# Conv phase: paired column-tiled za projection, full-height rate matmul, and a new order of logits, rates and gate tanh work on TensorE and ScalarE

A Trainium2 kernel in raw Bass, reviewed for correctness before it was run.

## The reference

~~~python
import math
import jax, jax.numpy as jnp
from jax import lax
import numpy as np
D_MODEL = 1024
BATCH = 1
SEQ = 512
DEPTH = 1
DEC_BATCH = 1
DEC_SEQ = 2048
PAST_LEN = 128
D_PLE = 256
RW_HEADS = 8
RW_HEAD_DIM = 64
RW_WIDTH = RW_HEADS * RW_HEAD_DIM
W_LORA = 64
A_LORA = 64
RW_CONV_COLS = 3 * RW_WIDTH + 2 * W_LORA + A_LORA
DA_HEADS = 4
DA_QK_DIM = 64
DA_V_DIM = 2 * DA_QK_DIM
DA_WIDTH = DA_HEADS * DA_V_DIM
MIX_WIDTH = RW_WIDTH + DA_WIDTH
IN_COLS = RW_CONV_COLS + RW_WIDTH + 4 * DA_WIDTH
CONV_WIDTH = 3
Q_BLOCK = 128
NORM_EPS = 1e-6
LN_X_EPS = 64e-5
KK_EPS = 1e-12
ALIBI_MAX_BIAS = 8.0
kernel_name = 'hybrid_rwkv7_diffattn_encoder'
def rmsnorm(x, g, eps=NORM_EPS):
    xf = x.astype(jnp.float32)
    y = xf * lax.rsqrt(jnp.mean(xf * xf, axis=-1, keepdims=True) + eps)
    return (y * g.astype(jnp.float32)).astype(x.dtype)
def centred_conv(x, w, b):
    pad = CONV_WIDTH // 2
    S = x.shape[1]
    xp = jnp.pad(x, ((0, 0), (pad, pad), (0, 0)))
    out = b
    for i in range(CONV_WIDTH):
        out = out + xp[:, i:i + S] * w[i]
    return out
def both_dirs(t):
    tm = jnp.moveaxis(t, 1, 0)
    return jnp.stack([tm, tm[::-1]], axis=1)
def rwkv7_mixer(c, w0, w_up, a0, a_up, k_k, k_a, r_k, ln_g, ln_b):
    f32 = jnp.float32
    B, S, _ = c.shape
    H, N = RW_HEADS, RW_HEAD_DIM
    o = 3 * RW_WIDTH
    r = c[..., :RW_WIDTH].astype(f32).reshape(B, S, H, N)
    k = c[..., RW_WIDTH:2 * RW_WIDTH].astype(f32).reshape(B, S, H, N)
    v = c[..., 2 * RW_WIDTH:o].astype(f32).reshape(B, S, H, N)
    zw = c[..., o:o + 2 * W_LORA].astype(f32).reshape(B, S, 2, W_LORA)
    za = c[..., o + 2 * W_LORA:].astype(f32)
    w_logit = w0.astype(f32) + jnp.einsum('bsdr,drc->bsdc', jnp.tanh(zw), w_up.astype(f32))
    decay = jnp.exp(-jnp.exp(-jax.nn.softplus(-w_logit) - 0.5)).reshape(B, S, 2, H, N)
    a = jax.nn.sigmoid(a0.astype(f32) + za @ a_up.astype(f32)).reshape(B, S, H, N)
    kk = k * k_k.astype(f32).reshape(H, N)
    kk = kk * lax.rsqrt(jnp.sum(kk * kk, axis=-1, keepdims=True) + KK_EPS)
    k = k * (1.0 + (a - 1.0) * k_a.astype(f32).reshape(H, N))
    dtm = jnp.moveaxis(decay, 1, 0)
    w_s = jnp.stack([dtm[:, :, 0], dtm[::-1, :, 1]], axis=1)
    xs = (both_dirs(r), w_s, both_dirs(k), both_dirs(v), both_dirs(-kk), both_dirs(kk * a))
    def step(state, inp):
        r_t, w_t, k_t, v_t, a_t, b_t = inp
        sa = jnp.einsum('dbhij,dbhj->dbhi', state, a_t)
        state = (state * w_t[..., None, :] + sa[..., :, None] * b_t[..., None, :]
                 + v_t[..., :, None] * k_t[..., None, :])
        y_t = jnp.einsum('dbhij,dbhj->dbhi', state, r_t)
        return state, y_t
    state0 = jnp.zeros((2, B, H, N, N), f32)
    _, ys = lax.scan(step, state0, xs)
    y = jnp.moveaxis(ys[:, 0] + ys[::-1, 1], 0, 1)
    mu = jnp.mean(y, axis=-1, keepdims=True)
    var = jnp.mean(jnp.square(y - mu), axis=-1, keepdims=True)
    y = ((y - mu) * lax.rsqrt(var + LN_X_EPS) * ln_g.astype(f32).reshape(H, N)
         + ln_b.astype(f32).reshape(H, N))
    bonus = jnp.sum(r * k * r_k.astype(f32), axis=-1, keepdims=True) * v
    return (y + bonus).reshape(B, S, RW_WIDTH)
def diff_attention_mixer(q, k, v, q_norm, k_norm, lam_vec, subln, lam_init):
    f32 = jnp.float32
    B, S, _ = q.shape
    H, d, dv = DA_HEADS, DA_QK_DIM, DA_V_DIM
    q = rmsnorm(q.reshape(B, S, H, 2, d), q_norm) * (d ** -0.5)
    k = rmsnorm(k.reshape(B, S, H, 2, d), k_norm)
    v = v.reshape(B, S, H, dv)
    lv = lam_vec.astype(f32)
    lam = jnp.exp(jnp.sum(lv[0] * lv[1])) - jnp.exp(jnp.sum(lv[2] * lv[3])) + lam_init
    slopes = 2.0 ** (-ALIBI_MAX_BIAS * jnp.arange(1, H + 1, dtype=f32) / H)
    nb = S // Q_BLOCK
    q_blocks = jnp.moveaxis(q.reshape(B, nb, Q_BLOCK, H, 2, d), 1, 0)
    starts = jnp.arange(nb, dtype=jnp.int32) * Q_BLOCK
    kpos = jnp.arange(S, dtype=jnp.int32)
    def attend(args):
        qb, q0 = args
        s = jnp.einsum('bqhmd,bkhmd->bhmqk', qb, k, preferred_element_type=f32)
        qpos = q0 + jnp.arange(Q_BLOCK, dtype=jnp.int32)
        dist = jnp.abs(qpos[:, None] - kpos[None, :]).astype(f32)
        s = s - slopes[None, :, None, None, None] * dist
        pr = jax.nn.softmax(s, axis=-1)
        att = pr[:, :, 0] - lam * pr[:, :, 1]
        return jnp.einsum('bhqk,bkhe->bqhe', att.astype(v.dtype), v)
    o = lax.map(attend, (q_blocks, starts))
    o = jnp.moveaxis(o, 0, 1).reshape(B, S, H, dv)
    o = rmsnorm(o, subln) * (1.0 - lam_init)
    return o.reshape(B, S, DA_WIDTH)
def hybrid_layer(h, p_i, lam_init, prm):
    u = rmsnorm(h, prm['norm_pre'])
    proj = u @ prm['w_in']
    o0 = RW_CONV_COLS
    o1 = o0 + RW_WIDTH
    o2 = o1 + DA_WIDTH
    o3 = o2 + DA_WIDTH
    o4 = o3 + DA_WIDTH
    c = centred_conv(proj[..., :o0], prm['rw_conv_w'], prm['rw_conv_b'])
    y_rw = rwkv7_mixer(c, prm['rw_w0'], prm['rw_w_up'], prm['rw_a0'], prm['rw_a_up'],
                       prm['rw_k_k'], prm['rw_k_a'], prm['rw_r_k'], prm['rw_ln_g'], prm['rw_ln_b'])
    y_rw = y_rw.astype(h.dtype) * jax.nn.silu(proj[..., o0:o1])
    y_da = diff_attention_mixer(proj[..., o1:o2], proj[..., o2:o3], proj[..., o3:o4],
                                prm['da_q_norm'], prm['da_k_norm'], prm['da_lambda'],
                                prm['da_subln'], lam_init)
    y_da = y_da.astype(h.dtype) * jax.nn.silu(proj[..., o4:])
    h = h + jnp.concatenate([y_rw, y_da], axis=-1) @ prm['w_out']
    e = rmsnorm(p_i @ prm['ple_proj'], prm['ple_norm'])
    gate = jax.nn.sigmoid(h @ prm['ple_gate_w'] + prm['ple_gate_b'])
    return h + gate * e
def run_trunk(x, p, params):
    h = x
    for i in range(DEPTH):
        prm = {name: arr[i] for name, arr in params.items()}
        lam_init = 0.8 - 0.6 * math.exp(-0.3 * i)
        h = hybrid_layer(h, p[i], lam_init, prm)
    return h
def setup_inputs(seed: int = 0) -> dict:
    key = jax.random.key(seed)
    ks = jax.random.split(key, 32)
    f32 = jnp.float32
    def nrm(k, shape, s):
        return s * jax.random.normal(k, shape, f32)
    return {
        'x_prompt': nrm(ks[0], (BATCH, SEQ, D_MODEL), 1.0),
        'x_sample': nrm(ks[1], (DEC_BATCH, DEC_SEQ, D_MODEL), 1.0),
        'p_prompt': nrm(ks[2], (DEPTH, BATCH, SEQ, D_PLE), 1.0),
        'p_sample': nrm(ks[3], (DEPTH, DEC_BATCH, DEC_SEQ, D_PLE), 1.0),
        'norm_pre': 1.0 + nrm(ks[4], (DEPTH, D_MODEL), 0.05),
        'w_in': nrm(ks[5], (DEPTH, D_MODEL, IN_COLS), D_MODEL ** -0.5),
        'w_out': nrm(ks[6], (DEPTH, MIX_WIDTH, D_MODEL), MIX_WIDTH ** -0.5),
        'rw_conv_w': jnp.array([0.25, 1.0, 0.25], f32)[None, :, None]
                     + nrm(ks[7], (DEPTH, CONV_WIDTH, RW_CONV_COLS), 0.05),
        'rw_conv_b': nrm(ks[8], (DEPTH, RW_CONV_COLS), 0.01),
        'rw_w0': nrm(ks[9], (DEPTH, 2, RW_WIDTH), 1.0) - 0.5,
        'rw_w_up': nrm(ks[10], (DEPTH, 2, W_LORA, RW_WIDTH), 0.5 * W_LORA ** -0.5),
        'rw_a0': nrm(ks[11], (DEPTH, RW_WIDTH), 0.1),
        'rw_a_up': nrm(ks[12], (DEPTH, A_LORA, RW_WIDTH), 0.5 * A_LORA ** -0.5),
        'rw_k_k': 0.85 + nrm(ks[13], (DEPTH, RW_WIDTH), 0.05),
        'rw_k_a': 1.0 + nrm(ks[14], (DEPTH, RW_WIDTH), 0.05),
        'rw_r_k': nrm(ks[15], (DEPTH, RW_HEADS, RW_HEAD_DIM), 0.1),
        'rw_ln_g': 1.0 + nrm(ks[16], (DEPTH, RW_WIDTH), 0.05),
        'rw_ln_b': nrm(ks[17], (DEPTH, RW_WIDTH), 0.01),
        'da_q_norm': 1.0 + nrm(ks[18], (DEPTH, 2, DA_QK_DIM), 0.05),
        'da_k_norm': 1.0 + nrm(ks[19], (DEPTH, 2, DA_QK_DIM), 0.05),
        'da_lambda': nrm(ks[20], (DEPTH, 4, DA_QK_DIM), 0.1),
        'da_subln': 1.0 + nrm(ks[21], (DEPTH, DA_V_DIM), 0.05),
        'ple_proj': nrm(ks[22], (DEPTH, D_PLE, D_MODEL), D_PLE ** -0.5),
        'ple_norm': 1.0 + nrm(ks[23], (DEPTH, D_MODEL), 0.05),
        'ple_gate_w': nrm(ks[24], (DEPTH, D_MODEL, D_MODEL), D_MODEL ** -0.5),
        'ple_gate_b': nrm(ks[25], (DEPTH, D_MODEL), 0.01),
    }
def reference(x_prompt, x_sample, p_prompt, p_sample, norm_pre, w_in, w_out,
              rw_conv_w, rw_conv_b, rw_w0, rw_w_up, rw_a0, rw_a_up, rw_k_k, rw_k_a, rw_r_k,
              rw_ln_g, rw_ln_b, da_q_norm, da_k_norm, da_lambda, da_subln,
              ple_proj, ple_norm, ple_gate_w, ple_gate_b):
    params = dict(norm_pre=norm_pre, w_in=w_in, w_out=w_out,
                  rw_conv_w=rw_conv_w, rw_conv_b=rw_conv_b, rw_w0=rw_w0, rw_w_up=rw_w_up,
                  rw_a0=rw_a0, rw_a_up=rw_a_up, rw_k_k=rw_k_k, rw_k_a=rw_k_a, rw_r_k=rw_r_k,
                  rw_ln_g=rw_ln_g, rw_ln_b=rw_ln_b, da_q_norm=da_q_norm, da_k_norm=da_k_norm,
                  da_lambda=da_lambda, da_subln=da_subln, ple_proj=ple_proj, ple_norm=ple_norm,
                  ple_gate_w=ple_gate_w, ple_gate_b=ple_gate_b)
    y_prompt = run_trunk(x_prompt, p_prompt, params)
    y_sample = run_trunk(x_sample, p_sample, params)
    return (y_prompt, y_sample)
_drawn_inputs = setup_inputs
def setup_inputs(seed=0):
    import zlib
    import numpy as np
    out = dict(_drawn_inputs(seed))
    spreads = {}
    factors = {'rw_conv_b': 8.0,
     'rw_a0': 3.01,
     'rw_k_k': 43.654,
     'rw_ln_g': 3.323,
     'rw_ln_b': 35.426,
     'da_q_norm': 4.342,
     'da_k_norm': 4.274,
     'da_subln': 4.184,
     'ple_norm': 2.705,
     'ple_gate_b': 35.044}
    for name, (base, spread) in spreads.items():
        noise = np.random.default_rng([zlib.crc32(name.encode()), seed]).standard_normal(out[name].shape)
        drawn = base * np.exp(spread * noise) if base else spread * noise
        out[name] = __import__('jax').numpy.asarray(drawn.astype(out[name].dtype))
    for name, factor in factors.items():
        out[name] = (out[name] * factor).astype(out[name].dtype)
    return out
~~~

## The kernel before

This version passed the check below.

Parts that the change does not touch are left out, as marked.

~~~python
import concourse.bass as bass
from concourse import mybir
from contextlib import ExitStack
F32 = mybir.dt.float32
ALU = mybir.AluOpType
ACT = mybir.ActivationFunctionType
AX = mybir.AxisListType
D_MODEL = 1024
D_PLE = 256
RW_HEADS, RW_DIM = 8, 64
RW_WIDTH = RW_HEADS * RW_DIM
LORA = 64
CONV_COLS = 3 * RW_WIDTH + 3 * LORA
DA_HEADS, DA_DIM = 4, 64
DA_WIDTH = DA_HEADS * 2 * DA_DIM
IN_COLS = CONV_COLS + RW_WIDTH + 4 * DA_WIDTH
P = 128
KC = D_MODEL // P
LAM_INIT = 0.8 - 0.6
NORM_EPS, LN_EPS, KK_EPS = 1e-6, 64e-5, 1e-12
W_SCALE = 0.6065306597126334
SLOPES = [2.0 ** (-8.0 * (h + 1) / DA_HEADS) for h in range(DA_HEADS)]
REST_COLS = [CONV_COLS + at for at in (512, 1024, 1536, 0, 2048)]
class Phase:
# ... lines 25 to 33 left out
    def sb(self, name, shape):
        return self.ctx.enter_context(self.nc.sbuf_tensor(f"{self.name}_{name}", shape, F32))
    def banks(self, name, n):
        return [self.ctx.enter_context(self.nc.psum_tensor(f"{self.name}_{name}{i}", [P, 512], F32)) for i in range(n)]
    def sem(self, name):
        self.sems.append(self.nc.alloc_semaphore(f"{self.name}_{name}"))
# ... lines 40 to 49 left out
PK_AR, PK_BK, PK_V, PK_RKK, PK_END = 0, 512, 1024, 1152, 1280
A_SLOT, R_SLOT = (0, 1), (1, 0)
DECAY_MID = 38.82
def vector_table(nc, rows, psum, eng_dma, sem, conv_w, conv_b, w0, a0, k_k, k_a, r_k):
    n = 0
    def load(dst, src):
        nonlocal n
        eng_dma.dma_start(dst, src).then_inc(sem, 16)
        n += 1
    full = CONV_COLS // P
# ... lines 60 to 68 left out
def conv_phase(nc, pack_room, corner_room, w, x_pair, qk_first, u_room, early, tokens, sequences, x_d, norm_pre, w_in, ident_d, uT_d, packs, ablk, w_up, a_up, vectors, table, full):
    BT = 512
    NB = tokens // BT
    NQ = BT // P
    G = RW_WIDTH // P
    NK = NB * G
    WIN = BT + 2
    HALF = WIN // 2
    NE = 2 * (NB - 1)
    with Phase(nc, "cv") as ph:
# ... lines 79 to 83 left out
        gain = ph.sb("gain", [P, KC])
        rows = ph.sb("rows", [T_END, P])
        half = ph.sb("half", [P, 12])
        nkk = ph.sb("nkk", [P, 4])
        ka2 = ph.sb("ka2", [P, 2, 4])
        mid = ph.sb("mid", [P, 2])
        ident = ph.sb("ident", [P, P])
        pair = ph.sb("pair", [P, 2])
        wup = ph.sb("wup", [P, RW_WIDTH])
        aup = ph.sb("aup", [LORA, RW_WIDTH])
        ones = ph.sb("ones", [P, P])
        zwin = ph.sb("zwin", [P, 2, WIN])
        zc = ph.sb("zc", [P, 2, BT])
        win = [ph.sb(f"win{i}", [P, 3, WIN]) for i in range(2)]
        kc = [ph.sb(f"kc{i}", [P, BT]) for i in range(2)]
        th = ph.sb("th", [P, 3, BT])
        ua = ph.sb("ua", [P, BT])
        sq = ph.sb("sq", [P, BT])
        st8 = ph.sb("st8", [P, 3, 8])
# ... lines 103 to 125 left out
        Z_AT = 3 * RW_WIDTH
        LAST = LORA
        A, BV, K, RKK = 0, 1, 2, 3
        R, V = 0, 1
# ... lines 130 to 133 left out
        def products(engine, k, d, signal):
# ... lines 135 to 138 left out
            for at, v, e in ((a_at, a[:, A, :, :], up[:, :, d, prev:prev + P]), (b_at, a[:, BV, :, :], dn[:, :, d, cur:cur + P]),
                             (r_at, c[:, R, :, :], up[:, :, d, cur:cur + P]), (b_at + P, a[:, K, :, :], dn[:, :, d, cur:cur + P])):
                engine.tensor_tensor(pk_of(k)[:, :, at:at + P], v, e, ALU.mult).then_inc(s[signal], 1)
        def unit(b, i, hf):
            return 28 * b + spread(b, i, hf)
        def rows_of(i):
            return LAST if i == 1 else P
        E = 1 if NE else 0
        NT = NQ * NB
        x_of = [x[0], x[1], pk[:, 0, :], pk[:, 1, :]] + [x[c % 2] for c in range(4, NT)]
        def x_landed(engine, c):
            engine.wait_ge(s[f"x_in{c if c < 4 else c % 2}"], 16 if c < 4 else 16 * (c // 2))
        def place(c):
            return c + (E if c else 0)
        def turned(c):
            return 2 * c + 2 + (E if c else 0)
        def spread(b, i, hf):
            return 2 * hf + i if b == 0 and i < 2 else 2 * i + hf
        @block.sync
        def _(sp):
            def load(c):
                if c >= 4:
                    sp.wait_ge(s["xt_ready"], turned(c - 4 if c < 6 else c - 2))
                sp.dma_start(x_of[c], x_v[c]).then_inc(s[f"x_in{c if c < 4 else c % 2}"], 16)
            load(0)
            sp.dma_start(ident[:, :], ident_d).then_inc(s["const"], 16)
            sp.dma_start(gain[:, :], norm_pre.rearrange("a (k p) -> p (a k)", p=P), allow_slow_non_contiguous=True).then_inc(s["const"], 16)
            load(1)
            if NE:
                for e in range(NB - 1):
                    sp.dma_start(edge_x[2 * e:2 * e + 2, :], x_d[BT * (e + 1) - 1:BT * (e + 1) + 1, :]).then_inc(s["edge_in"], 16)
            sp.dma_start(w[:, :, Z_AT:Z_AT + 3 * LORA], w_v[:, :, Z_AT:Z_AT + 3 * LORA]).then_inc(s["w_z"], 16)
            load(2)
            load(3)
            sp.wait_ge(s["cleared"], 1)
            assert vector_table(nc, rows, None, sp, s["tab"], *vectors) == 13
            sp.dma_start(wup[:, :], w_up[0].rearrange("d r c -> (d r) c")).then_inc(s["lora"], 16)
            sp.dma_start(aup[:, :], a_up[0]).then_inc(s["lora"], 16)
            if NT > 4:
                load(4)
            for name, at in (("w_r", 0), ("w_k", 512), ("w_v", 1024)):
                sp.dma_start(w[:, :, at:at + 512], w_v[:, :, at:at + 512]).then_inc(s[name], 16)
            def store_pack(k):
                b, g = k // G, k % G
                if k < NK - 1:
                    sp.wait_ge(s["prod"], 8 * k + 8)
                else:
# ... lines 186 to 197 left out
            def store_u(b):
                sp.wait_ge(s["u_ready"], b + 1)
                sp.dma_start(uT_d[b], uT[b % 2][:, :, 1:BT + 1]).then_inc(s["u_stored"], 16)
            for k in range(NK):
                if k + 5 < NT:
# ... lines 203 to 210 left out
            sp.wait_ge(s["u_stored"], 16 * (NB - 1))
            sp.dma_start(x_pair[:, :].rearrange("p (k t) -> p k t", k=KC), uT_d[0][:, :, 0:2 * P]).then_inc(s["u_rest"], 16)
            for i in range(2):
                sp.wait_ge(s["pj_ready"], unit(NB - 1, 3 * G - 1 + i, 1) + 1)
                sp.dma_start(w[:, :, 512 * i:512 * i + 512], w_v[:, :, REST_COLS[i]:REST_COLS[i] + 512]).then_inc(s[f"w_rest{i}"], 16)
                if i == 0:
                    store_corners(NK - 3)
            sp.wait_ge(s["pj_ready"], 28 * NB)
            sp.dma_start(w[:, :, 1024:1536], w_v[:, :, REST_COLS[2]:REST_COLS[2] + 512]).then_inc(early["w2"], 16)
            sp.wait_ge(s["u_stored"], 16 * NB)
# ... lines 221 to 233 left out
        def _(pool):
            n = 0
            def setup(ins):
                nonlocal n
                n += 1
                ins.then_inc(s["setup"], 1)
                pool.wait_ge(s["setup"], n)
            nc.gpsimd.memset(rows[:, :], 0.0).then_inc(s["cleared"], 1)
            setup(nc.gpsimd.memset(edge_u[:, :, :, :], 0.0))
            setup(nc.gpsimd.memset(pair[:, :], 0.0))
            setup(nc.gpsimd.memset(ones[:, :], 1.0))
            setup(nc.gpsimd.memset(fb[:, :, 0, 0:1], 0.0))
            setup(nc.gpsimd.memset(fb[:, :, 1, P:P + 1], 0.0))
            setup(nc.gpsimd.memset(mid[:, 0:1], DECAY_MID))
            setup(nc.gpsimd.memset(mid[:, 1:2], -DECAY_MID))
            for h in range(2):
                setup(nc.gpsimd.memset(pair[64 * h:64 * h + 64, h:h + 1], 1.0))
            assert n == 9
            setup(nc.gpsimd.memset(full[:, 0:1, :], 1.0))
            setup(nc.gpsimd.memset(full[:, NK * NQ + 1:NK * NQ + 2, :], 1.0))
            for k in range(NK):
                pool.wait_ge(s["exp_done"], 3 * k + 3)
                pool.wait_ge(s["packed"], k + 1)
                if k == NK - 1:
                    pool.wait_ge(s["pj_ready"], 28 * (NB - 1))
                    pool.wait_ge(s["u_stored"], 16 * (NB - 1))
                elif k:
                    pool.wait_ge(s["pk_stored"], 48 * k)
                    pool.wait_ge(s["am_ready"], k)
                products(nc.gpsimd, k, 0, "prod")
# ... lines 264 to 266 left out
        def _(act):
# ... lines 268 to 271 left out
                if c >= 4:
                    act.wait_ge(s["xn"], place(c - 4) + 1)
                nc.scalar.activation(junk[:, :], x_of[c], ACT.Square, accum_out=xs[:, c % 4, 0:1]).then_inc(s["x_sq"], 1)
            def x_root(c):
                act.wait_ge(s["x_mean"], place(c) + 1)
                nc.scalar.activation(xs[:, c % 4, 2:3], xs[:, c % 4, 1:2], ACT.Sqrt).then_inc(s["x_root"], 1)
            def evict(b, i, hf, dst):
                n = unit(b, i, hf)
                act.wait_ge(s["pj_ready"], n + 1)
                nc.scalar.copy(dst[0:rows_of(i), HALF * hf:HALF * hf + HALF], pj[n % 3][0:rows_of(i), 0:HALF]).then_inc(s["pj_evac"], 1)
            def first(dst, src, m, signal):
                r = LAST if m == 13 else P
                nc.scalar.activation(dst, src[0:r, 1:BT + 1], ACT.Identity, bias=table[0:r, T_BIAS + m:T_BIAS + m + 1],
                                     scale=table[0:r, T_CONV + 14 + m:T_CONV + 14 + m + 1]).then_inc(s[signal], 1)
            def z_part(b):
                if b == 0:
                    for hf in range(2):
                        for i in range(2):
                            evict(b, i, hf, zwin[:, i, :])
                for i in range(2):
                    if b:
                        act.wait_ge(s["zconv"], 2 * b)
                        for hf in range(2):
                            evict(b, i, hf, zwin[:, i, :])
                    act.wait_ge(s["pj_evac"], unit(b, i, 1) + 1)
                    if b:
                        act.wait_ge(s["lg_ready"], 8 * b)
                    first(zc[0:rows_of(i), i, :], zwin[:, i, :], 12 + i, "zfirst")
                act.wait_ge(s["zconv"], 2 * b + 1)
                nc.scalar.activation(zc[:, 0, :], zc[:, 0, :], ACT.Tanh).then_inc(s["tz"], 1)
            def column(k, i):
                b, g = k // G, k % G
                if k >= 2:
                    act.wait_ge(s["conv"], 3 * (k - 2) + i + 1)
                for hf in range(2):
                    evict(b, 2 + 3 * g + i, hf, win[k % 2][:, i, :])
                act.wait_ge(s["pj_evac"], unit(b, 2 + 3 * g + i, 1) + 1)
                if i == 1 and k >= 2:
                    act.wait_ge(s["packed"], k - 1)
# ... lines 311 to 315 left out
            def head_evict(m):
                act.wait_ge(s["pj_ready"], 28 * NB + m + 1)
                nc.scalar.copy(qk_first[m % 2][:, 512 * (m // 2):512 * (m // 2) + 512], pj[(28 * NB + m) % 3][:, :]).then_inc(s["pj_evac"], 1)
            def root(k):
                act.wait_ge(s["var_ready"], k + 1)
                nc.scalar.activation(st8[:, 1, :], st8[:, 0, :], ACT.Sqrt).then_inc(s["root_ready"], 1)
            def decays(k):
# ... lines 323 to 329 left out
                nc.scalar.activation(full[:, at:at + NQ, :], fb[:, :, :, :].rearrange("p q d t -> p q (d t)")[:, :, P:P + 2], ACT.Exp).then_inc(s["exp_done"], 1)
            def squash(k, i):
                g = k % G
                act.wait_ge(s["lg_ready"], 2 * k + (1 if i < 2 else 2))
                if k:
                    act.wait_ge(s["scanned"] if i < 2 else s["packed"], k)
                nc.scalar.activation(th[:, i, :], lg[i % 2][:, :], ACT.Tanh, scale=0.5, bias=half[:, 4 * i + g:4 * i + g + 1]).then_inc(s["th_ready"], 1)
            def square(k):
                act.wait_ge(s["conv"], 3 * k + 2)
# ... lines 339 to 341 left out
            def corner(k, h):
                act.wait_ge(s["am_ready"], k + 1)
                if k and k < NK - 1:
                    act.wait_ge(s["ab_stored"], 64 * k)
                nc.scalar.copy((ab if k < NK - 1 else ab_last)[:, :, h, :, :], am[h][:, :].rearrange("p (d q t) -> p d q t", d=2, q=NQ)).then_inc(s["am_evac"], 1)
            act.wait_ge(s["setup"], 4)
            nc.scalar.activation(st8[:, 1, 0:1], ones[:, 0:1], ACT.Sqrt)
            x_square(0)
# ... lines 350 to 365 left out
            for k in range(NK + 2):
                if k < NK:
                    if k % G == 0:
                        z_part(k // G)
                    if k:
                        root(k - 1)
                    if k + 4 < NT:
                        x_root(k + 4)
                    column(k, 0)
                    squash(k, 0)
                    squash(k, 1)
                    column(k, 1)
                elif k == NK:
                    root(k - 1)
                if k >= 2:
                    corner(k - 2, 0)
                    corner(k - 2, 1)
                if 1 <= k <= NK:
                    decays(k - 1)
                if k >= NK:
                    head_evict(2 * (k - NK))
                    head_evict(2 * (k - NK) + 1)
                if k < NK:
                    squash(k, 2)
                    if k + 5 < NT:
                        x_square(k + 5)
                    square(k)
                    column(k, 2)
        @block.vector
        def _(dve):
            st = Steps(dve, s["step"], 0)
            def x_mean(i, at, n=P):
                dve.wait_ge(s["x_sq"], i + 1)
                nc.vector.tensor_scalar(xs[0:n, at, 1:2], xs[0:n, at, 0:1], 1.0 / D_MODEL, NORM_EPS, ALU.mult, ALU.add).then_inc(s["x_mean"], 1)
            def x_scale(i, at, tile, n=P):
                dve.wait_ge(s["x_root"], i + 1)
                nc.vector.reciprocal(xs[0:n, at, 3:4], xs[0:n, at, 2:3]).then_inc(s["x_step"], 1)
                dve.wait_ge(s["x_step"], i + 1)
# ... lines 404 to 406 left out
            def x_evict(c, grp):
                b, t = c // NQ, c % NQ
                dve.wait_ge(s["xt_ready"], turned(c) - 1 + grp)
                if c and t == 0 and grp == 0:
                    if b >= 2:
                        dve.wait_ge(s["pj_ready"], 28 * (b - 1))
                        dve.wait_ge(s["u_stored"], 16 * (b - 1))
                    x_edges(b)
# ... lines 415 to 418 left out
                if t == NQ - 1 and grp:
                    dve.wait_ge(s["xt_evac"], 2 * c + 2)
                    dve.sem_inc(s["u_ready"], 1)
            def tap(src, dst, m, signal, rws=P):
                st.step(nc.vector.scalar_tensor_tensor(dst, src[0:rws, 0:BT], table[0:rws, T_CONV + m:T_CONV + m + 1], dst, ALU.mult, ALU.add))
                st.settle()
                nc.vector.scalar_tensor_tensor(dst, src[0:rws, 2:BT + 2], table[0:rws, T_CONV + 28 + m:T_CONV + 29 + m],
                                               dst, ALU.mult, ALU.add).then_inc(s[signal], 1)
            def z_taps(b):
                for i in range(2):
# ... lines 429 to 462 left out
            def pack(k):
# ... lines 464 to 479 left out
                st.settle()
            dve.wait_ge(s["setup"], 11)
            dve.wait_ge(s["const"], 32)
            x_mean(0, 0)
# ... lines 484 to 492 left out
            if NE:
                dve.wait_ge(s["xt_ready"], 3)
                nc.vector.tensor_tensor(edge_u[:, :, 1:NB, :].rearrange("p k e s -> p k (e s)"), lg[0][:, 0:KC * NE].rearrange("p (k e) -> p k e", k=KC),
                                        gain[:, :].unsqueeze(2).to_broadcast([P, KC, NE]), ALU.mult).then_inc(s["edge_ready"], 1)
                for i, e in enumerate(edges):
                    dve.wait_ge(s["edge_ready"], i + 1)
# ... lines 499 to 541 left out
            dve.wait_ge(s["packed"], NK)
            dve.wait_ge(s["pj_ready"], 28 * (NB - 1))
            dve.wait_ge(s["u_stored"], 16 * (NB - 1))
            products(nc.vector, NK - 1, 1, "prod_last")
        @block.tensor
        def _(pe):
# ... lines 548 to 563 left out
            def column(b, i, halves=(0, 1)):
                m, r = (12 + i if i < 2 else 4 * ((i - 2) % 3) + (i - 2) // 3), rows_of(i)
                if b == 0:
                    pe.wait_ge(s["w_z"] if i < 2 else s[("w_r", "w_k", "w_v")[(i - 2) % 3]], 16)
                if i == 0:
                    if b or halves[-1]:
                        pe.wait_ge(s["u_ready"], b + 1)
                    else:
                        pe.wait_ge(s["xt_evac"], 4)
                for hf in halves:
                    n = unit(b, i, hf)
                    if n >= 3:
                        pe.wait_ge(s["pj_evac"], n - 2)
                    for c in range(KC):
                        last = nc.tensor.matmul(pj[n % 3][0:r, 0:HALF], w[:, c, m * P:m * P + r], uT[b % 2][:, c, HALF * hf:HALF * hf + HALF],
                                                start=(c == 0), stop=(c == KC - 1))
                    last.then_inc(s["pj_ready"], 1)
            def norms_turn(k):
                pe.wait_ge(s["rb_ready"], k + 1)
                for q in range(NQ):
                    last = nc.tensor.transpose(stb[:, q * P:(q + 1) * P], rb[:, q, :], ident[:, :])
                last.then_inc(s["tr_ready"], 1)
            def logits(k):
                c = slice(k % G * P, k % G * P + P)
                pe.wait_ge(s["tz"], k // G + 1)
                if k:
                    pe.wait_ge(s["th_ready"], 3 * k)
                for d in range(2):
                    last = nc.tensor.matmul(lg[d][:, :], wup[64 * d:64 * d + 64, c], zc[64 * d:64 * d + 64, 0, :], start=True, stop=True)
                last.then_inc(s["lg_ready"], 1)
            def rates(k):
                c = slice(k % G * P, k % G * P + P)
                pe.wait_ge(s["zconv"], 2 * (k // G) + 2)
                pe.wait_ge(s["th_ready"], 3 * k + 1)
                nc.tensor.matmul(lg[0][:, :], aup[:, c], zc[0:LORA, 1, :], start=True, stop=True).then_inc(s["lg_ready"], 1)
            def sums(k):
                pe.wait_ge(s["sq_ready"], k + 1)
                if k:
                    pe.wait_ge(s["packed"], k)
                else:
                    pe.wait_ge(s["table_ready"], 1)
                pe.wait_ge(s["xt_evac"], 2 * min(k + 5, NT))
                for q in range(NQ):
                    last = nc.tensor.matmul(stb[:, 2 * q:2 * q + 2], sq[:, q * P:(q + 1) * P], pair[:, :], start=True, stop=True)
# ... lines 608 to 629 left out
            def head(first, count):
                for at in range(first, first + count):
                    m, k = at // KC, at % KC
                    n = 28 * NB + m
                    if k == 0:
                        pe.wait_ge(s["u_rest"], 16)
                        pe.wait_ge(s[f"w_rest{m // 2}"], 16)
                        pe.wait_ge(s["pj_evac"], n - 2)
                    last = nc.tensor.matmul(pj[n % 3][:, :], first_u[:, k, m % 2 * P:m % 2 * P + P], w[:, k, 512 * (m // 2):512 * (m // 2) + 512],
                                            start=(k == 0), stop=(k == KC - 1))
                    if k == KC - 1:
                        last.then_inc(s["pj_ready"], 1)
            pe.wait_ge(s["const"], 32)
            pe.wait_ge(s["setup"], 11)
            x_turn(0, 0)
            x_turn(0, 1)
            if NE:
                pe.wait_ge(s["xn"], 2)
                for j in range(KC):
                    last = nc.tensor.transpose(lg[0][:, j * NE:(j + 1) * NE], edge_x[0:NE, j * P:(j + 1) * P], ident[0:NE, 0:NE])
                last.then_inc(s["xt_ready"], 1)
            x_turn(1, 0)
            x_turn(1, 1)
            column(0, 0, (0,))
            x_turn(2, 0)
            x_turn(2, 1)
            column(0, 1, (0,))
            x_turn(3, 0)
            x_turn(3, 1)
            column(0, 0, (1,))
            pe.wait_ge(s["tab"], 13 * 16)
            pe.wait_ge(s["xt_evac"], 8)
            nc.tensor.transpose(stb[:, 0:T_END], rows[:, :], ident[0:T_END, 0:T_END]).then_inc(s["tr_ready"], 1)
            column(0, 1, (1,))
            pe.wait_ge(s["lora"], 32)
            for k in range(NK + 2):
                b, g = k // G, k % G
                if k < NK:
                    if g == 0 and b:
                        column(b, 0)
                        column(b, 1)
                    column(b, 2 + 3 * g)
                if 1 <= k <= NK:
                    norms_turn(k - 1)
                if k < NK:
                    logits(k)
                    column(b, 3 + 3 * g)
                if k >= 2:
                    corners(k - 2)
                if k == NK:
                    head(4, 14)
                if k == NK + 1:
                    head(18, 14)
                if k < NK:
                    if k + 4 < NT:
                        x_turn(k + 4, 0)
                    rates(k)
                    if k + 4 < NT:
                        x_turn(k + 4, 1)
                    column(b, 4 + 3 * g)
                if k < NK:
                    sums(k)
                if k == NK - 1:
                    head(0, 4)
def rest_phase(nc, following, room, w_in_place, first_u, qk, u_room, early, tokens, uT_d, w_in, q_gain, k_gain, ident_d, q_kT, v_tok, gates, ablk, tblk, nblk):
    NT = tokens // P
    NJ = NT // 4
    G = RW_WIDTH // P
    B = 64
    SHORT = 9
    with Phase(nc, "rs") as ph:
# ... lines 701 to 744 left out
        def _(sp):
            def load_u(b):
                if b >= 2:
                    sp.wait_ge(s["tm_ready"], nth[2 * b - 2, 0] if b > 2 else 6)
                sp.dma_start(uT[b % 2][:, :, :], uT_d[b // 2][:, :, 2 * P * (b % 2):2 * P * (b % 2) + 2 * P]).then_inc(s[f"u_in{b % 2}"], 16)
            def load_a(j):
                if j >= 2:
# ... lines 752 to 774 left out
            for i, g in enumerate([q_gain] * 4 + [k_gain]):
                sp.dma_start(gains[:, i:i + 1], g.rearrange("a m d -> (m d) a"), allow_slow_non_contiguous=True).then_inc(s["const"], 16)
            for t in range(NT + 2):
                if t % 2 == 0 and t // 2 + 1 < NT // 2:
# ... lines 779 to 821 left out
        def _(act):
# ... lines 823 to 858 left out
            def plain(t):
                act.wait_ge(s["tm_ready"], nth[t, 2] + 1)
                if t >= 2:
                    act.wait_ge(s[f"tok_stored{t % 2}"], 48 * (t // 2))
                nc.scalar.copy(tok_out[t % 2][:, 0, :], tm[nth[t, 2] % 6][:, :]).then_inc(s["v_evac"], 1)
            def half_tanh(t, u):
                act.wait_ge(s["tm_ready"], nth[t, u] + 1)
                nc.scalar.activation(tok_out[t % 2][:, u - 2, :], tm[nth[t, u] % 6][:, :], ACT.Tanh, scale=0.5).then_inc(s["th_ready"], 1)
            act.wait_ge(s["eps_ready"], 1)
            for t in range(NT + 2):
                if t >= 2:
                    turned(t - 2)
                if t - 1 in finished:
                    j = finished[t - 1]
                    act.wait_ge(s["solved"], j + 1)
                    nc.scalar.copy(al[j % 2][:, :, :], tt[j % 2][:, :, :].rearrange("p j t -> p t j")).then_inc(s["turned"], 1)
                if 1 <= t <= NT:
                    scaled(t - 1, 0)
# ... lines 877 to 889 left out
        def _(dve):
            st = Steps(dve, s["step"], 0)
            def solve(i):
                for j, k in pieces[i] if i < len(pieces) else []:
                    T, A = tt[j % 2], al[j % 2]
# ... lines 895 to 969 left out
class UnitAhead:
    def __init__(self, nc, pack_room, mask_room, packs, tblk, nblk, ident_d):
# ... lines 972 to 979 left out
        self.s = {n: nc.alloc_semaphore(f"un_{n}") for n in ("in0", "in1", "in2", "ident", "masked", "zeroed")}
        self.carried = nc.alloc_semaphore("ch_carry0")
# ... lines 982 to 1003 left out
def unit_phase(nc, ahead, sequences, tokens, packs, tblk, nblk, carry, local, kept, ident_d, full):
    G = RW_WIDTH // P
    NCH = tokens // P
    NI = G * NCH
    with Phase(nc, "un") as ph:
# ... lines 1009 to 1035 left out
        SU_AK, SU_RK, SU_OFF, SU_RB = (0, 128), (128, 0), (256, 384), (320, 256)
# ... lines 1037 to 1087 left out
        def _(pool):
            n = 0
            def setup(ins):
                nonlocal n
                n += 1
                ins.then_inc(s["setup"], 1)
                pool.wait_ge(s["setup"], n)
            setup(nc.gpsimd.memset(pair[:, :], 0.0))
            for h in range(2):
# ... lines 1097 to 1114 left out
        def _(act):
# ... lines 1116 to 1119 left out
            def turned(n, j, par):
                act.wait_ge(s["va_ready"], n + 1)
                nc.scalar.copy(vz[par][:, :], tr[0][:, 0:P]).then_inc(s["va_evac"], 1)
                for h in range(2):
                    nc.scalar.copy(ax[par][:, :, h, 64 * h:64 * h + 64], tr[0][:, P:3 * P].rearrange("p (d c) -> p d c", d=2)[:, :, 64 * h:64 * h + 64]).then_inc(s["va_evac"], 1)
                act.wait_ge(s["bk_ready"], n + 1)
                nc.scalar.copy(bk_tok[par][:, :, :, :].rearrange("p k d c -> p (k d c)"), tr[1][:, :]).then_inc(s["bk_evac"], 1)
            def body(n, j, par, more):
                if more:
# ... lines 1129 to 1131 left out
                act.wait_ge(s["wz_ready"], n + 1)
                nc.scalar.copy(wz[par][:, :, :, :].rearrange("p d h c -> p (d h c)"), wb[:, :]).then_inc(s["wz_evac"], 1)
                if n < NCH:
                    act.wait_ge(s[f"carry{par}"], j * 16 + 16)
                act.wait_ge(s[f"local{n % 3}"], n // 3 * 16 + 16)
                for h in range(2):
                    hs, ys = slice(64 * h, 64 * h + 64), slice(64 - 64 * h, 128 - 64 * h)
                    act.wait_ge(s["out_ready"], n * 2 + h + 1)
                    nc.scalar.copy(local_out[n % 3][ys, 0, :], ob[h][ys, 0:P]).then_inc(s["y_evac"], 1)
                    if h == 0:
                        own(n, par, 0)
                if not more:
                    own(n, par, 1)
            def own(n, par, h):
                hs = slice(64 * h, 64 * h + 64)
                act.wait_ge(s["carry_evac"], n * 4 + 2 * h + 10)
                nc.scalar.copy(carry_at(n, par, hs, slice(0, 2), 192, 256), ob[h][hs, 384:512].rearrange("p (d c) -> p d c", d=2)).then_inc(s["own_evac"], 1)
            turned(0, 0, 0)
            chunks(act, body)
# ... lines 1151 to 1201 left out
        def _(pe):
            pe.wait_ge(s["ident"], 16)
            mm = nc.tensor.matmul
            def scores(n, j, par, d):
# ... lines 1206 to 1215 left out
                for h in range(2):
                    hs = slice(64 * h, 64 * h + 64)
                    mm(sc[h][:, 0:256], p_[hs, b_at + P:b_at + 256], p_[hs, ar:ar + 256], start=True, stop=True).then_inc(s["sc_ready"], 1)
            def turned(n, j, par):
                p_ = pk[n % 3]
                pe.wait_ge(s["va_evac"], n * 3 + 3)
                pe.wait_ge(s["bonus_evac"], n * 2 + 2)
                if n == 0:
                    pe.wait_ge(s["setup"], 3)
                mm(tr[0][:, 384:386], p_[:, PK_RKK:PK_RKK + P], pair[:, :], start=True, stop=True)
                for k, at in enumerate([PK_V] + [PK_AR + 256 * d + P * A_SLOT[d] for d in range(2)]):
# ... lines 1227 to 1267 left out
            def outputs(n, par):
# ... lines 1269 to 1273 left out
                V = [vz[par][:, 64 * h:64 * h + 64] for h in range(2)]
# ... lines 1275 to 1310 left out
def chain_phase(nc, units, tokens, sequences, carry, local, kept, y, following, ident, ident_d):
    G = RW_WIDTH // P
    NCH = tokens // P
    with Phase(nc, "ch") as ph:
        cb = [units.carry_in] + [units.room[:, 512 * i:512 * i + 512].rearrange("p (d n) -> p d n", d=2) for i in range(3)]
        H = [units.room[:, 1536 + 512 * i:2048 + 512 * i].rearrange("p (u c) -> p u c", c=64) for i in range(2)]
# ... lines 1317 to 1405 left out
class Ahead:
    def __init__(self, nc, ctx, name, first, count, q_kT, v_tok, last=False, spare=None):
        t0, S, HD = first * P, count * P, DA_HEADS
        self.nc, self.S = nc, S
        def room(n, used, least):
            return ctx.enter_context(nc.sbuf_tensor(f"{name}_{n}", [P, max(used, least) if last else used], F32))
# ... lines 1412 to 1418 left out
        self.s = {n: nc.alloc_semaphore(f"{name}_{n}") for n in ("k0", "k1", "k2", "k3", "v0", "v1", "v2", "v3", "q0", "wide0", "wide1", "y_stored")}
# ... lines 1420 to 1432 left out
    def places(self):
        self.nc.gpsimd.iota(self.wide[:, :], pattern=[[-1, 2 * self.S - P]], base=self.S - P, channel_multiplier=1,
                            allow_small_or_imprecise_dtypes=True).then_inc(self.s["wide0"], 1)
    def distances(self, dve, part):
        width = (2 * self.S - P) // 8
# ... lines 1438 to 1440 left out
class OutputAhead:
    def __init__(self, nc, ctx, idle, last, spare, y, o_tok, local, gates, rows, w_out):
        G = RW_WIDTH // P
# ... lines 1444 to 1447 left out
        self.st = ctx.enter_context(nc.sbuf_tensor("fn_st", [P, 4, 24], F32))
# ... lines 1449 to 1456 left out
        self.bonus, self.ln_g, self.ln_b, self.subln = [ctx.enter_context(nc.sbuf_tensor(f"fn_{n}", shape, F32)) for n, shape in (
            ("bonus", [P, 2, G, P]), ("ln_g", [P, 512]), ("ln_b", [P, 512]), ("subln", [P, P]))]
        self.s = {n: nc.alloc_semaphore(f"fn_{n}") for n in ("in_y0", "in_o0", "in_y", "rows", "wo0", "wo1", "t_wo", "y_turned", "y_evac", "centred", "sq_o", "sum_o", "sq_y",
# ... lines 1460 to 1468 left out
    def load(self, sp):
        sp.dma_start(self.y0, self.y_from[0]).then_inc(self.s["in_y0"], 16)
        for dst, src in self.mixed_from:
            sp.dma_start(dst, src).then_inc(self.s["in_o0"], 16)
        for dst, src in self.row_from:
            sp.dma_start(dst, src).then_inc(self.s["rows"], 16)
    def load_weights(self, sp, scored, before, per_head):
        sp.wait_ge(self.s["var"], 1)
# ... lines 1477 to 1576 left out
def attention_phase(nc, name, first, count, q_kT, o_tok, lam_d, ident, here, following, output):
    S = count * P
    W = min(S, 1024)
    NG = S // W
    GP = 2 * NG
    R = max(1, S // 1024)
    BR = count // R
    t0 = first * P
    HD = DA_HEADS
    LAST = count * HD
    with Phase(nc, name) as ph:
# ... lines 1588 to 1602 left out
        gb = [ph.ctx.enter_context(nc.psum_tensor(f"{name}_g{i}", [P, W], F32)) for i in range(2)]
# ... lines 1604 to 1648 left out
        def _(act):
            def distances(n):
                if n >= 2:
                    act.wait_ge(s["red"], 4 * GP * (n - 1))
                at = (count - 1 - n) * P
                nc.scalar.copy(nd[n % 2][:, 0:S], wide[:, at:at + S]).then_inc(s["nd_ready"], 1)
            def exp(g, m):
                act.wait_ge(s["nm_ready"], 2 * g + m + 1)
# ... lines 1657 to 1830 left out
def output_phase(nc, tokens, x_d, p_d, y, local, gates, o_tok, h_d, out_d, w_out, ple_proj, gate_w, rows, ident, here):
    G = RW_WIDTH // P
    NP = tokens // (2 * P)
    HALF = D_MODEL // 2
    Q = KC // 2
# ... lines 1836 to 1839 left out
    with Phase(nc, "fn") as ph:
# ... lines 1841 to 1879 left out
        def _(sp):
# ... lines 1881 to 1906 left out
            for m in range(NP):
# ... lines 1908 to 1919 left out
                if m == NP - 1:
                    sp.wait_ge(s["tr1_ready"], 3 * NP)
                    for dst, src in ((ple_norm, ple_norm_d), (gate_b, gate_b_d)):
                        sp.dma_start(dst, src.broadcast_to([P, D_MODEL])).then_inc(s["late_rows"], 16)
            store_h(NP - 1)
            for m in range(NP):
# ... lines 1926 to 1937 left out
        def _(pool):
# ... lines 1939 to 1944 left out
            def add_m1(g):
                pool.wait_ge(s["m1_copied"], g + 1)
                for i, j in ((0, 1), (1, 1), (1, 0)):
# ... lines 1948 to 1951 left out
                    else:
# ... lines 1953 to 1957 left out
                        dst, src = zz[:, i, cols(j)], gate_b[:, cols(j)]
                    nc.gpsimd.tensor_tensor(dst, src, m1[g % 2][:, :], ALU.add).then_inc(s["m1_added"], 1)
            left(0)
            for g in range(2 * NP):
# ... lines 1962 to 1965 left out
        def _(act):
# ... lines 1967 to 1980 left out
            def copy_m1(g):
                act.wait_ge(s["prod"], 7 * g + 1)
                if g >= 2:
                    act.wait_ge(s["m1_added"], 3 * (g - 2) + 3)
                nc.scalar.copy(m1[g % 2][:, :], banks(g)[0][:, :]).then_inc(s["m1_copied"], 1)
            def left(g, what):
                bank, at = (1, bank1(g, 0 if what == A12 else 1)) if what != A11 else (0, bank0(g, 0))
                act.wait_ge(s[f"tr{bank}_ready"], at + 1)
                nc.scalar.copy(ops[g % 2][:, what, :, :].rearrange("p k t -> p (k t)"), tr[bank][:, :]).then_inc(s["op_act"], 1)
                act.wait_ge(s["op_act"], 3 * g + 1 + (A11, A12, A22).index(what))
                act.sem_inc(s[f"tr{bank}_free"], 1)
# ... lines 1992 to 2261 left out
PARAMS = ["x", "p", "norm_pre", "w_in", "w_out", "rw_conv_w", "rw_conv_b", "rw_w0", "rw_w_up", "rw_a0", "rw_a_up", "rw_k_k",
          "rw_k_a", "rw_r_k", "rw_ln_g", "rw_ln_b", "da_q_norm", "da_k_norm", "da_lambda", "da_subln", "ple_proj", "ple_norm",
          "ple_gate_w", "ple_gate_b", "ident"]
def hybrid_encoder(nc, a, out, sequences):
    tokens = a["x"].shape[0]
    G = RW_WIDTH // P
    NI = G * (tokens // P)
    def scratch(name, shape):
        return nc.dram_tensor(f"scratch_{name}", shape, F32).ap()
# ... lines 2271 to 2283 left out
    with ExitStack() as ctx:
        table = ctx.enter_context(nc.sbuf_tensor("table", [P, T_END], F32))
        full = ctx.enter_context(nc.sbuf_tensor("full", [P, NI + 2, 2], F32))
        pack_room, corner_room = [ctx.enter_context(nc.sbuf_tensor(n, [P, k], F32)) for n, k in (("pack_room", 4096), ("corner_room", 1024))]
        units = UnitAhead(nc, pack_room, corner_room, packs, tblk, nblk, a["ident"])
        stage = ctx.enter_context(ExitStack())
        w = stage.enter_context(nc.sbuf_tensor("w", [P, KC, CONV_COLS], F32))
        x_pair = stage.enter_context(nc.sbuf_tensor("x_pair", [P, 2 * D_MODEL], F32))
        qk_first = [stage.enter_context(nc.sbuf_tensor(f"qk_first{i}", [P, D_MODEL], F32)) for i in range(2)]
        u_room = stage.enter_context(nc.sbuf_tensor("u_room", [P, KC * (512 + 2)], F32))
        early = {n: nc.alloc_semaphore(f"early_{n}") for n in ("w2", "al_in0")}
# ... lines 2295 to 2298 left out
        ident = ctx.enter_context(nc.sbuf_tensor("ident", [P, P], F32))
        ahead = Ahead(nc, ctx, "at0", *sequences[0], q_kT, v_tok)
        with ExitStack() as pair:
            kept = pair.enter_context(nc.sbuf_tensor("kept", [P, NI - tokens // P, 2, 256], F32))
# ... lines 2303 to 2311 left out
def kernel(**inputs):
# ... lines 2313 to 2322 left out
    a = {n: nc.dram_tensor(f"in_{n}_dram", arrays[n].shape, mybir.dt.from_np(arrays[n].dtype), kind="ExternalInput").ap() for n in PARAMS}
    out = nc.dram_tensor("out_dram", (sum(lengths), D_MODEL), F32, kind="ExternalOutput").ap()
# ... lines 2325 to 2330 left out
~~~

## The change

The two 64-row halves of the `za` projection now go to opposite column halves of the PE array, in two `pj` banks, so that their matmuls can overlap. The rate matmul becomes a full 128-row contraction by zero-filling the lower halves of `aup` and `zc[:, 1, :]`. TensorE issues the second column and the corners before `logits(k)`, and runs `rates(k)` after the third column. ScalarE's evictions and `squash` calls move to match.

~~~diff
--- before.py
+++ after.py
@@ -89,9 +89,9 @@
         mid = ph.sb("mid", [P, 2])
         ident = ph.sb("ident", [P, P])
         pair = ph.sb("pair", [P, 2])
         wup = ph.sb("wup", [P, RW_WIDTH])
-        aup = ph.sb("aup", [LORA, RW_WIDTH])
+        aup = ph.sb("aup", [P, RW_WIDTH])
         ones = ph.sb("ones", [P, P])
         zwin = ph.sb("zwin", [P, 2, WIN])
         zc = ph.sb("zc", [P, 2, BT])
         win = [ph.sb(f"win{i}", [P, 3, WIN]) for i in range(2)]
@@ -152,9 +152,9 @@
             return c + (E if c else 0)
         def turned(c):
             return 2 * c + 2 + (E if c else 0)
         def spread(b, i, hf):
-            return 2 * hf + i if b == 0 and i < 2 else 2 * i + hf
+            return 2 * i + hf
         @block.sync
         def _(sp):
             def load(c):
                 if c >= 4:
@@ -172,9 +172,9 @@
             load(3)
             sp.wait_ge(s["cleared"], 1)
             assert vector_table(nc, rows, None, sp, s["tab"], *vectors) == 13
             sp.dma_start(wup[:, :], w_up[0].rearrange("d r c -> (d r) c")).then_inc(s["lora"], 16)
-            sp.dma_start(aup[:, :], a_up[0]).then_inc(s["lora"], 16)
+            sp.dma_start(aup[0:LORA, :], a_up[0]).then_inc(s["lora"], 16)
             if NT > 4:
                 load(4)
             for name, at in (("w_r", 0), ("w_k", 512), ("w_v", 1024)):
                 sp.dma_start(w[:, :, at:at + 512], w_v[:, :, at:at + 512]).then_inc(s[name], 16)
@@ -250,8 +250,10 @@
                 setup(nc.gpsimd.memset(pair[64 * h:64 * h + 64, h:h + 1], 1.0))
             assert n == 9
             setup(nc.gpsimd.memset(full[:, 0:1, :], 1.0))
             setup(nc.gpsimd.memset(full[:, NK * NQ + 1:NK * NQ + 2, :], 1.0))
+            setup(nc.gpsimd.memset(aup[LORA:P, :], 0.0))
+            setup(nc.gpsimd.memset(zc[LORA:P, 1, :], 0.0))
             for k in range(NK):
                 pool.wait_ge(s["exp_done"], 3 * k + 3)
                 pool.wait_ge(s["packed"], k + 1)
                 if k == NK - 1:
@@ -277,23 +279,20 @@
                 nc.scalar.activation(xs[:, c % 4, 2:3], xs[:, c % 4, 1:2], ACT.Sqrt).then_inc(s["x_root"], 1)
             def evict(b, i, hf, dst):
                 n = unit(b, i, hf)
                 act.wait_ge(s["pj_ready"], n + 1)
-                nc.scalar.copy(dst[0:rows_of(i), HALF * hf:HALF * hf + HALF], pj[n % 3][0:rows_of(i), 0:HALF]).then_inc(s["pj_evac"], 1)
+                at = LORA * hf if i == 1 else 0
+                nc.scalar.copy(dst[0:rows_of(i), HALF * hf:HALF * hf + HALF], pj[n % 3][at:at + rows_of(i), 0:HALF]).then_inc(s["pj_evac"], 1)
             def first(dst, src, m, signal):
                 r = LAST if m == 13 else P
                 nc.scalar.activation(dst, src[0:r, 1:BT + 1], ACT.Identity, bias=table[0:r, T_BIAS + m:T_BIAS + m + 1],
                                      scale=table[0:r, T_CONV + 14 + m:T_CONV + 14 + m + 1]).then_inc(s[signal], 1)
             def z_part(b):
-                if b == 0:
-                    for hf in range(2):
-                        for i in range(2):
-                            evict(b, i, hf, zwin[:, i, :])
                 for i in range(2):
                     if b:
                         act.wait_ge(s["zconv"], 2 * b)
-                        for hf in range(2):
-                            evict(b, i, hf, zwin[:, i, :])
+                    for hf in range(2):
+                        evict(b, i, hf, zwin[:, i, :])
                     act.wait_ge(s["pj_evac"], unit(b, i, 1) + 1)
                     if b:
                         act.wait_ge(s["lg_ready"], 8 * b)
                     first(zc[0:rows_of(i), i, :], zwin[:, i, :], 12 + i, "zfirst")
@@ -371,27 +370,28 @@
                         root(k - 1)
                     if k + 4 < NT:
                         x_root(k + 4)
                     column(k, 0)
-                    squash(k, 0)
-                    squash(k, 1)
                     column(k, 1)
                 elif k == NK:
                     root(k - 1)
                 if k >= 2:
                     corner(k - 2, 0)
                     corner(k - 2, 1)
+                if k < NK:
+                    squash(k, 0)
+                    squash(k, 1)
                 if 1 <= k <= NK:
                     decays(k - 1)
                 if k >= NK:
                     head_evict(2 * (k - NK))
                     head_evict(2 * (k - NK) + 1)
                 if k < NK:
-                    squash(k, 2)
                     if k + 5 < NT:
                         x_square(k + 5)
                     square(k)
                     column(k, 2)
+                    squash(k, 2)
         @block.vector
         def _(dve):
             st = Steps(dve, s["step"], 0)
             def x_mean(i, at, n=P):
@@ -569,8 +569,17 @@
                     if b or halves[-1]:
                         pe.wait_ge(s["u_ready"], b + 1)
                     else:
                         pe.wait_ge(s["xt_evac"], 4)
+                if i == 1:
+                    pe.wait_ge(s["pj_evac"], unit(b, 1, 1) - 2)
+                    for c in range(KC):
+                        for hf in range(2):
+                            last = nc.tensor.matmul(pj[unit(b, 1, hf) % 3][LORA * hf:LORA * hf + LORA, 0:HALF], w[:, c, m * P:m * P + r],
+                                                    uT[b % 2][:, c, HALF * hf:HALF * hf + HALF], start=(c == 0), stop=(c == KC - 1))
+                            if c == KC - 1:
+                                last.then_inc(s["pj_ready"], 1)
+                    return
                 for hf in halves:
                     n = unit(b, i, hf)
                     if n >= 3:
                         pe.wait_ge(s["pj_evac"], n - 2)
@@ -594,9 +603,11 @@
             def rates(k):
                 c = slice(k % G * P, k % G * P + P)
                 pe.wait_ge(s["zconv"], 2 * (k // G) + 2)
                 pe.wait_ge(s["th_ready"], 3 * k + 1)
-                nc.tensor.matmul(lg[0][:, :], aup[:, c], zc[0:LORA, 1, :], start=True, stop=True).then_inc(s["lg_ready"], 1)
+                if k == 0:
+                    pe.wait_ge(s["setup"], 13)
+                nc.tensor.matmul(lg[0][:, :], aup[:, c], zc[:, 1, :], start=True, stop=True).then_inc(s["lg_ready"], 1)
             def sums(k):
                 pe.wait_ge(s["sq_ready"], k + 1)
                 if k:
                     pe.wait_ge(s["packed"], k)
@@ -652,16 +663,15 @@
             x_turn(1, 1)
             column(0, 0, (0,))
             x_turn(2, 0)
             x_turn(2, 1)
-            column(0, 1, (0,))
             x_turn(3, 0)
             x_turn(3, 1)
             column(0, 0, (1,))
             pe.wait_ge(s["tab"], 13 * 16)
             pe.wait_ge(s["xt_evac"], 8)
             nc.tensor.transpose(stb[:, 0:T_END], rows[:, :], ident[0:T_END, 0:T_END]).then_inc(s["tr_ready"], 1)
-            column(0, 1, (1,))
+            column(0, 1)
             pe.wait_ge(s["lora"], 32)
             for k in range(NK + 2):
                 b, g = k // G, k % G
                 if k < NK:
@@ -671,23 +681,23 @@
                     column(b, 2 + 3 * g)
                 if 1 <= k <= NK:
                     norms_turn(k - 1)
                 if k < NK:
-                    logits(k)
                     column(b, 3 + 3 * g)
                 if k >= 2:
                     corners(k - 2)
+                if k < NK:
+                    logits(k)
                 if k == NK:
                     head(4, 14)
                 if k == NK + 1:
                     head(18, 14)
                 if k < NK:
                     if k + 4 < NT:
                         x_turn(k + 4, 0)
-                    rates(k)
-                    if k + 4 < NT:
                         x_turn(k + 4, 1)
                     column(b, 4 + 3 * g)
+                    rates(k)
                 if k < NK:
                     sums(k)
                 if k == NK - 1:
                     head(0, 4)
~~~

## The check

The check is the build for the chip, then a run in the instruction-level simulator with its race detector on. The run must end, and the outputs must be finite and agree with the reference within bounds. The ways it can end:

A. it passes
B. a data race: two accesses to the same memory (SBUF, PSUM or DRAM) that nothing orders, a PSUM bank conflict among them
C. a semaphore race: a wait that different increments can meet, or an increment or clear that is not ordered with a wait and can change what the wait sees
D. deadlock or hang: instructions wait on each other for ever, whether the build finds the cycle, the simulator stops, or the run times out
E. NaN or inf turns up in an output or on the way
F. wrong values: finite, but they differ from the reference by more than the check allows
G. a read of memory that was never written or still holds another tile's data, or an access out of bounds
H. the build refuses the kernel: no space, an operand or instruction that the hardware rules do not allow, or a check of the builder such as low-precision accumulation
I. the chip stops the program with an error

## The review, before the run

**`pj` banks and unit numbers.** `spread` is now `2 * i + hf` for every block. TensorE issues block 0 as `column(0, 0, (0,))`, `column(0, 0, (1,))`, `column(0, 1)`, which are units 0, 1, 2, 3. `z_part` evicts 0, 1, then 2, 3. In the `i == 1` branch, units 28b+2 and 28b+3 need `pj_evac` at 28b and 28b+1. The single wait `unit(b, 1, 1) - 2` equals 28b+1 and covers both.

The two interleaved accumulation groups sit in different banks, so neither `start` clears the other's bits. At `c == KC-1`, `hf` 0 signals before `hf` 1, so `pj_ready` keeps unit order. `evict` reads partitions `LORA * hf` onward, where that half was written. The other SP and DVE thresholds on `pj_ready` are for whole blocks or for `i >= 11`, and are unchanged.

**Startup.** The table transpose follows unit 1 and needs no `pj` eviction. `column(0, 1)` needs only `pj_evac >= 1`. Its second half reads the upper part of `uT`, and `column(0, 0, (1,))` has already waited for `u_ready`. ScalarE waits for its own `pj_evac` before each `first`.

**Zero fill.** `aup[LORA:P]` and `zc[LORA:P, 1, :]` are setups 12 and 13. `rates(0)` waits for `setup` 13, and `lora` 32 covers the DMA rows. The visible writer of `zc[:, 1]`, `first`, stays on 64 rows, and Tanh touches only index 0. The tile height change costs no space, since an allocation takes its bytes on all partitions anyway.

**`lg` banks.** `lg_ready` still counts logits 2k+1, then rates 2k+2. `th_ready` still counts 3k+1, 3k+2, 3k+3. `rates(k)` overwrites `lg[0]` after `th_ready >= 3k+1`. `logits(k+1)` waits for 3k+3. `z_part(b)` guards `zc` with `lg_ready >= 8b`, which is rates(4b-1).

**Cycle through `squash(k, 0/1)`.** It now follows `column(k, 1)` and `corner(k-2)`.
- `column(k, 1)` wants `packed >= k-1`, which `squash(k-1, 2)` already waited for.
- `corner(k-2)` wants `corners(k-2)`, hence Pool products(k-2), hence `decays(k-2)` from the previous turn.
- TensorE now runs `corners(k-2)` before `logits(k)`, so no wait points backwards.

**Cycle through `squash(k, 2)`.** It now follows `x_square(k+5)`, `square(k)` and `column(k, 2)`. `rates(k)` follows `x_turn(k+4, 1)` and the third column. This deadlocks only if VectorE demands `th_ready` 3k+3 before it scales or evicts chunk k+4, or before it finishes the second conv tap. The natural reader is `pack(k)`, as `packed >= k` guards the reuse of `th[2]`. `pack(k)` needs `norms_turn(k)` from the next turn. That follows `sums(k)`, which itself waits for `xt_evac` of chunk k+4. The order is consistent.

**Protection lost by moving.** `square(k)` used to follow the `rates(k)` wait. It still follows `root(k-1)` and the logits wait, both after `sums(k-1)` read `sq`. `column(k, 2)` no longer follows `packed >= k`. Some of its own guards are in lines left out, as is the alias behind `junk`. `x_turn(k+4, 1)` no longer follows the rates wait. `rates` itself only waited for `zconv` and `squash(k, 0)`, so `x_turn` must already carry its own bank guard.

**Build rules.** A 128-row stationary operand with 64 output partitions starting at 64 is a legal column tile. Per the Trainium skill's TensorE page, the output's start partition selects that tile. ScalarE reads 64 partitions from 64 and writes to 0, both aligned starts.

**Numerics.** The added contraction rows are zero times zero.

**Least trusted place:** the moved `rates`/`squash(k, 2)` against the unseen VectorE loop and the unseen guards of `x_turn` and `column(k, 2)`.

A 77%, B 7%, C 1%, D 8%, E 1%, F 2%, G 1%, H 3%, I 0%.

Forecast: A

## The result

The version passed the check. It also gave the right result on a Trainium2 chip.

## Which parts matter

Each of these was run through the same check:

- the change without its part at lines 93 to 176 (from `aup = ph.sb("aup", [LORA, RW_WIDTH])`) of the kernel before: was refused by the build ("IndexError: slice (Some(64), Some(128), None) for dimension 0 is out of range [0, 64] for [64, 512] /   line 2336, in kernel: hybrid_encoder(nc, a, out, [(0, chunks[0]), (chunks[0], chunks[1])]) /   line 2305, in hybrid_encoder: conv_phase(nc, pack_room, corner_room, w, x_pair, qk_first, u_room, early, tokens, sequences, a["x"], a["norm_pre"], a["w_in"][0], a["ident"], uT_d, packs, ablk, a["rw_w_up"], a["rw_a_up"],")
- the change without its part at lines 254 to 290 (from `for k in range(NK):`) of the kernel before: failed with a data race ("RaceCondition: Single-core race (core 0) / WRITE(cv_zwin) without proper synchronization with prior op WRITE(cv_zwin) which is Activation instruction #15, but this WRITE is only synchronized with Activation instructions through #13. / Prior Instruction I-620 : ACT TensorCopy wait:S[cv_pj_ready]>=2 out=[dt.float32@cv_zwin_set+257:[[1028, 128], [1, 257]]] in=[dt.float32@cv_pj1_set:[[512, 128], [1, 257]]]  update:S[cv_pj_evac]++1")
- the change without its part at lines 598 to 663 (from `nc.tensor.matmul(lg[0][:, :], aup[:, c], zc[0:LORA, 1, :], start=True,`) of the kernel before: was refused by the build ("AssertionError: matmul contraction dimension (K) mismatch: lhsT has 128, rhs has 64 /   line 2304, in hybrid_encoder: conv_phase(nc, pack_room, corner_room, w, x_pair, qk_first, u_room, early, tokens, sequences, a["x"], a["norm_pre"], a["w_in"][0], a["ident"], uT_d, packs, ablk, a["rw_w_up"], a["rw_a_up"], /   line 546, in conv_phase: @block.tensor")

## Why

**Projection order and eviction order.** With `return 2 * i + hf`, block 0 uses units 0 and 1 for `zw` and 2 and 3 for `za`. TensorE issues them in that order. `z_part` evicts in that order too, since `for hf in range(2):` now sits inside `for i in range(2):` for every block. So `act.wait_ge(s["pj_evac"], unit(b, i, 1) + 1)` really stands for the evictions it names.

One run fails with the old order. Without the part that drops the old loop of `z_part` (and also holds the new `evict` and Pool's two fills), the old loop meets the new `spread`, and evicts units 0, 2, 1, 3, and then the new inner loop evicts units 0 and 1 again. The wait before the first `first` would then be `pj_evac >= 2`, which units 0 and 2 can meet, but the run stops ahead of it, where the second eviction of unit 1 writes `zwin` again. Unit 1 is the third eviction. The tool's prior instruction fits: it waits for `pj_ready` at 2, reads `cv_pj1` and writes `cv_zwin` at 257, which is `HALF`. The later access is a write of `cv_zwin` that is not printed; `first` only reads `zwin`, so the reported pair does not include that read.

**Paired matmuls.** Units 28b+2 and 28b+3 need `pj_evac` at 28b and 28b+1, and `unit(b, 1, 1) - 2` is 28b+1. The units are consecutive, so `n % 3` gives two different banks, and one group's `start` cannot clear the other's bits. `evict` shifts by `LORA * hf`, to the rows the second half wrote. Without that shift it would copy rows this group never wrote (not run alone).

**Full-height rate matmul.** `rates` contracts over 128 rows, so the lower halves of `aup` and `zc[:, 1, :]` must hold zeros. Pool clears them as setups 12 and 13, and `pe.wait_ge(s["setup"], 13)` orders the first use after both. The visible writers, `first` and the `aup` DMA, stay on rows 0 to 63.

Two runs show the shape coupling. With `aup` at 64 rows the build stops on "slice (Some(64), Some(128), None) for dimension 0 is out of range [0, 64] for [64, 512]". With the old moving operand it stops on "lhsT has 128, rhs has 64". On the printed lines, dropping only the wait for 13 would leave TensorE unordered with Pool's fills (not run).

**New order inside a turn.** Both engines agree on it.
- TensorE does the second column, `corners(k - 2)` and then `logits(k)`. ScalarE does `column(k, 1)`, `corner(k - 2, ...)` and then `squash(k, 0)`.
- TensorE does the third column and then `rates(k)`. ScalarE does `column(k, 2)` and then `squash(k, 2)`.

The `pj` ring fits. If the third column's units are u and u+1, they need units u-3 and u-2 evicted. These are the second half of `column(k, 0)` and the first half of `column(k, 1)`, both ahead of the squashes. The next turn's first column needs units u-1 and u evicted. Unit u belongs to `column(k, 2)`, which on the printed lines needs no result of `rates(k)`.

**Counters.** `lg_ready` still reads 2k+1 after logits and 2k+2 after rates. `th_ready` still passes 3k+1, 3k+2 and 3k+3. Hence `lg_ready >= 8 * b` still means `rates(4b-1)`, the last reader of `zc` before `z_part(b)` rewrites it.

**What the evidence does not settle.** No run leaves out the `i == 1` branch alone, or the moves of `squash`, `logits` and `rates`. Much of the VectorE loop and the body of `x_turn` are left out. There the pass itself is the evidence.

## On a chip

The chip run gave the right result, so the column tile at output partition 64 and the two open groups in separate banks work there; the TensorE page of the Trainium skill takes the column tile from the output's start partition. Neither the check nor the stated chip result gives a time. Whether the paired matmuls overlap or the new order is faster stays open.

## The review in hindsight

The forecast was right. The deciding step was to list the units as TensorE issues them (0, 1, 2, 3) and as `z_part` evicts them ("evicts 0, 1, then 2, 3"). The run with the old eviction order, which also lacked the new `evict` and the fills, failed with a race whose prior access is the eviction of unit 1. The shape and zero-fill check was also on the two places where the other runs were refused.

One real gap: the review tested the moved `rates` and `squash(k, 2)` for cycles, but did not count the `pj_evac` ring through the reordered turn. The lines to do so are printed: `pe.wait_ge(s["pj_evac"], n - 2)` against the order of `column(k, 0)`, `column(k, 1)` and `column(k, 2)`. The count comes out safe, so nothing was lost. Its chance for a deadlock covered the unseen VectorE loop and was marked as such.

## What to carry to other kernels

When a function that numbers work units changes, list the order in which the producer issues them and the order in which the consumer drains them. Where a wait on a bare count stands for particular units, check that the increments that can meet it are those units' own.

When a matmul's contraction is padded to full height, follow the new height through the tile shape, the fill, the DMA slice and both operands, and make the first use wait for the fills. Two accumulation groups open at once that both begin with `first_mm` need separate banks or quadrants, because a `first_mm` clears the bits of its whole bank on the quadrants it writes.
